# A change to a kernel

A Trainium2 kernel in raw Bass. Each change is traced through the code before it is run; then its result is given, and at the end why.

## The inputs

From the reference program:

~~~python
D_MODEL = 1024
BATCH = 1
SEQ = 256
DEPTH = 1
PLE_DIM = 256
EPS = 1e-6
LRU_WIDTH = 1024
LRU_BLOCKS = 8
LRU_BLOCK = LRU_WIDTH // LRU_BLOCKS
LRU_CONV = 4
LRU_C = 8.0
N_HEADS = 8
HEAD_DIM = 128
N_KV_HEADS = 2
GROUP = N_HEADS // N_KV_HEADS
ATTN_WIDTH = N_HEADS * HEAD_DIM
KV_WIDTH = N_KV_HEADS * HEAD_DIM
IDX_HEADS = 8
IDX_DIM = 64
TOPK_MAX = 256
Q_BLOCK = 128
N_BUCKETS = 32
MAX_DISTANCE = 128
D_FF = 3072
FFN_CONV = 3
IN_SPLITS = (LRU_WIDTH, LRU_WIDTH, ATTN_WIDTH, KV_WIDTH, KV_WIDTH,
             IDX_HEADS * IDX_DIM, IDX_DIM, IDX_HEADS, D_MODEL, D_MODEL)
IN_WIDTH = sum(IN_SPLITS)
CHUNK = 64
LEFT_CHUNKS = 8
BAND = (LEFT_CHUNKS + 1) * CHUNK
NEG = -1e30
A_HEADS = 8
A_HEAD_DIM = 64
A_WIDTH = A_HEADS * A_HEAD_DIM
REL_CLIP = 128
B_HEADS = 4
B_HEAD_DIM = 64
B_V_DIM = 2 * B_HEAD_DIM
B_QK_WIDTH = B_HEADS * 2 * B_HEAD_DIM
B_WIDTH = B_HEADS * B_V_DIM
T5_BUCKETS = 32
T5_MAX_DIST = 128
N_BRANCH = 2
D_FF_2 = 2816
_drawn_inputs = setup_inputs
def setup_inputs(seed=0):
    out = dict(first_inputs(seed))
    for name, value in second_inputs(seed + 1).items():
        if name != "x":
            out[name + "_2"] = value
    return out
def setup_inputs(seed=0):
    import zlib
    import numpy as np
    out = dict(_drawn_inputs(seed))
    spreads = {}
    factors = {'lru_conv_b': 3.221,
     'lru_ba': 64.0,
     'lru_bx': 40.198,
     'q_norm': 7.33,
     'k_norm': 8.0,
     'ffn_conv_b': 8.0,
     'ple_norm': 6.156,
     'ffn1_norm_2': 3.158,
     'b_gate_2': 8.0,
     'rel_bias_a_2': 22.392,
     'lambda_q2_2': 45.432,
     'lambda_k2_2': 200.0,
     'subln_g_2': 3.654,
     'ffn2_norm_2': 3.857,
     'lambda_k1_2': 2.898}
    for name, (base, spread) in spreads.items():
        noise = np.random.default_rng([zlib.crc32(name.encode()), seed]).standard_normal(out[name].shape)
        drawn = base * np.exp(spread * noise) if base else spread * noise
        out[name] = __import__('jax').numpy.asarray(drawn.astype(out[name].dtype))
    for name, factor in factors.items():
        out[name] = (out[name] * factor).astype(out[name].dtype)
    return out
~~~

## The kernel

This version passes the check below. Parts that the changes do not touch are left out, as marked.

~~~python
import math
from contextlib import ExitStack
import numpy as np
import concourse.bass as bass
from concourse import mybir
F32 = mybir.dt.float32
F32R = mybir.dt.float32r
ACT = mybir.ActivationFunctionType
ALU = mybir.AluOpType
AX = mybir.AxisListType.X
P = 128
T = 256
D = 1024
K = D // P
EPS = 1e-6
NEG = -1e30
# ... lines 17 to 23 left out
REL = 384
# ... lines 25 to 111 left out
def build(nc, A, onehots, out):
    with ExitStack() as ctx:
        def sb(name, shape, dt=F32):
            return ctx.enter_context(nc.sbuf_tensor(name, shape, dt))
        def sem(name):
            return ctx.enter_context(nc.semaphore(name))
# ... lines 118 to 127 left out
        page_y = sb("page_y", [P, K, T])
        page_q = sb("page_q", [P, K, T])
        bias8 = sb("bias8", [P, 8, T])
        bias4 = sb("bias4", [P, 4, T])
        vals = sb("vals", [P, 2048])
        logit = sb("logit", [P, 4, 512])
        turned = sb("turned", [P, 2, 512])
        mask = sb("mask", [P, 2, T])
        kt1 = sb("kt1", [P, 512])
        root = sb("root", [P, 512])
        pT = sb("pT", [P, 2, T])
        ident = sb("ident", [P, P])
        ones = sb("ones", [P, T])
        prm = sb("prm", [P, 256])
        cvec = sb("cvec", [P, 3, 8])
        gsub = sb("gsub", [P, 1])
        lam = sb("lam", [P, 8])
        wi_s = sb("wi_s", [P, 16])
        top8 = sb("top8", [P, 8])
        count = sb("count", [P, 2])
        nmax = sb("nmax", [P, 4, 4])
        esum = sb("esum", [P, 4, 4])
        eps = sb("eps", [P, 1])
# ... lines 151 to 157 stand in the diff
        score_bank = banks[3:5]
        turn_bank, o_bank, stat_bank = banks[5], banks[6], banks[7]
# ... lines 160 to 168 stand in the diff
        squares = page_y
        v1 = vals[:, 0:512]
        qidx = vals[:, 512:1536].rearrange("p (m t) -> p m t", m=4)
        kidx = vals[:, 1536:1792]
        decay = vals[:, 512:1536].rearrange("p (m t) -> p m t", m=4)
        va = vals[:, 0:1024]
        vb = vals[:, 1024:2048]
        lr, li, lsq = page_y[:, 0:4, :], page_y[:, 4:8, :], bias4
        prow = page_g[:, 0:len(PARAM_ROWS), 0:P]
        score, work, equal, running = page_y[:, 0:2, :], page_y[:, 2, :], page_y[:, 3, :], page_y[:, 4, :]
        chosen = page_y[:, 5, :]
        hot = logit[0:32, 0:2, :].rearrange("p a b -> p (a b)")[:, 0:2 * REL]
        rb32 = logit[0:32, 2, 0:8]
        t532 = logit[0:32, 2, 8:12]
        clip_table = turned[0:8, 1, 0:REL]
        lamv = logit[:, 3, 0:256].rearrange("p (v d) -> p v d", v=4)
        lamp = logit[:, 3, 256:384].rearrange("p (v d) -> p v d", v=2)
        ob_diag = page_y[:, 0:4, :].rearrange("p k t -> p (k t)")
        ptok = turned[:, 0, :].rearrange("p (i d) -> p i d", i=2)
        def param(name, r=0):
            c = COLUMN[name] + r
            return prm[:, c:c + 1] if isinstance(c, int) else prm[:, bass.ds(c, 1)]
# ... lines 191 to 197 left out
        read_a, read_d = sem("read_a"), sem("read_d")
        lo_done = sem("lo_done")
        late_lows = sem("late_lows")
        hi_done = sem("hi_done")
        consts = sem("consts")
# ... lines 203 to 209 stand in the diff
            sem("sq_done"), sem("stat_done"), sem("root_done"), sem("diag_done"), sem("inv_done"))
        xn_done, xh_done = sem("xn_done"), sem("xh_done")
        hsq, hstat, hroot, hdiag, hinv, hnorm = sem("hsq"), sem("hstat"), sem("hroot"), sem("hdiag"), sem("hinv"), sem("hnorm")
        s_done, relu_done, logit_done, exp_done, prob_done = sem("s_done"), sem("relu_done"), sem("logit_done"), sem("exp_done"), sem("prob_done")
        score_acc, masked, topk_done, mask_done = sem("score_acc"), sem("masked"), sem("topk_done"), sem("mask_done")
        tr_done, pt_done, o_done, oh_done, ol_done, ob_ready = (
            sem("tr_done"), sem("pt_done"), sem("o_done"), sem("oh_done"), sem("ol_done"), sem("ob_ready"))
        dve_seq, act_seq, pool_seq = sem("dve_seq"), sem("act_seq"), sem("pool_seq")
        tap_done, gelu_done, lru_y, yh_done = sem("tap_done"), sem("gelu_done"), sem("lru_y"), sem("yh_done")
        wi_turned, wi_ready, ki_twice = sem("wi_turned"), sem("wi_ready"), sem("ki_twice")
        ob_copied = sem("ob_copied")
        lru_exp, lru_sq, lru_m2, lru_mult, lru_h, lru_ix = (
            sem("lru_exp"), sem("lru_sq"), sem("lru_m2"), sem("lru_mult"), sem("lru_h"), sem("lru_ix"))
# ... lines 223 to 241 left out
        def _(sp):
            xin = A["x"][0].rearrange("(i p) d -> p i d", p=P)
            for h in range(2):
                for i in range(2):
                    sp.dma_start(xtok[:, i, h * 512:(h + 1) * 512], xin[:, i, h * 512:(h + 1) * 512]).then_inc(x_loaded[h], 16)
            def view(name):
                return A[name][0].rearrange("(k p) n -> p k n", p=P)
            def load(u, pieces, i3=0):
                if u >= RING:
                    sp.wait_ge(rest, u - RING + 1 + 3 * i3)
                transfers = pieces(raw[:, u % RING, :])
                for dst, src in transfers:
                    sp.dma_start(dst, src).then_inc(loaded[u % RING], LOADED // len(transfers))
# ... lines 255 to 259 left out
            def small_loads():
                for t, rows in enumerate(PARAM_ROWS[1:], 1):
                    r = 0
                    for name, n in rows:
                        a = A[name]
                        if len(a.shape) == 3:
                            a = a.rearrange("l j d -> l (j d)")
                        src = a.rearrange("l (r p) -> (l r) p", p=P) if len(a.shape) == 2 else a.rearrange("(r p) -> r p", p=P)
                        sp.dma_start(prow[r:r + n, t, :], src).then_inc(prm_loaded, 16)
                        r += n
                sp.dma_start(rb32, A["rel_bias"]).then_inc(misc_loaded, 16)
                with nc.allow_non_contiguous_dma(reason="128 elements"):
                    sp.dma_start(t532, A["t5_bias_2"].rearrange("h b -> b h")).then_inc(misc_loaded, 16)
                sp.dma_start(hot, onehots).then_inc(misc_loaded, 16)
                for v, name in enumerate(("lambda_q1_2", "lambda_k1_2", "lambda_q2_2", "lambda_k2_2")):
                    sp.dma_start(lamv[:, v, :], A[name].to_broadcast([P, 64])).then_inc(misc_loaded, 16)
# ... lines 276 to 281 stand in the diff
            load(U["KI"], ki_pieces)
            for m in range(2):
                load(U["QI"] + m, cols("w_in", 3584 + 256 * m))
            small_loads()
            for name, c0, n in (("K", 3072, 1), ("V", 3328, 1), ("Q", 2048, 4), ("LX0", 0, 1), ("LG0", 1024, 1),
                                ("LX1", 256, 1), ("LG1", 1280, 1), ("LX2", 512, 1), ("LG2", 1536, 1),
# ... lines 288 to 293 stand in the diff
                    return [(s[:, g], A[w][0, 4 * m:4 * m + 4].rearrange("n c d -> c n d"))
                            for g, w in enumerate(("lru_wa", "lru_wx"))]
                return pieces
            load(U["RI0"], gates(0))
# ... lines 298 to 306 stand in the diff
                wv = A[w][0].rearrange("(k p) (g n) -> p k g n", p=P, g=2)
                def pieces(i3, r):
                    def make(slot):
                        s = slot.rearrange("p (k g n) -> p k g n", k=K, g=2)
                        return [(s[:, :, g, :], wv[:, :, g, bass.ds((i3 * 3 + r) * P, P)]) for g in range(2)]
                    return make
                with sp.Fori(0, n_hidden // 3) as i:
# ... lines 314 to 317 left out
            def load_down(name, w, parts):
                wv = A[w][0].rearrange("(k p) n -> p k n", p=P)
                with sp.Fori(0, K) as c:
# ... lines 321 to 344 left out
            for h in range(2):
                for i in range(2):
# ... lines 347 to 356 stand in the diff
        def o_view(t):
            if t < 12:
# ... lines 359 to 366 left out
            nh = len(heads)
            src = (o_bank if t < 12 else ob_raw(t))[part, 0:nh * P].rearrange("p (n t) -> p n t", n=nh)
            return part, tiles, slice(i * P, i * P + P), src
        @block.scalar
        def _(act):
            def round_unit(u, i3=0):
# ... lines 373 to 376 left out
                act.activation(wh[:, u % RING, 0:w], raw[:, u % RING, 0:w], ACT.Copy).then_inc(rounded, 1)
            def group_done(g, i3=0):
                act.wait_ge(mm_done, g + 1 + 3 * i3)
            def evac(g, dst, src=None, func=ACT.Copy, **kw):
                group_done(g)
                act.activation(dst, lin[g % 3][:, :] if src is None else src, func, **kw).then_inc(read_a, 1)
            def square_x(event, value, k0, nk):
                act.wait_ge(event, value)
                act.activation(squares[:, k0:k0 + nk, :], x[:, k0:k0 + nk, :], ACT.Square).then_inc(sq_done, 1)
# ... lines 386 to 392 left out
            def norm_high(n):
                if n in UNSCALED:
                    act.wait_ge(inv_done, n + 1)
                    act.activation(root[:, T:2 * T], stat_bank[:, 0:T], ACT.Copy).then_inc(inv_copied, 1)
                for k in range(K):
                    act.wait_ge(xn_done, K * n + k + 1)
                    high, _, t0 = normed(n)
                    act.activation(high[:, t0 + k, :], squares[:, k, :], ACT.Copy).then_inc(xh_done, 1)
# ... lines 401 to 406 left out
            act.activation(prm[:, 0:8], score_bank[1][:, 0:8], ACT.Copy).then_inc(gain_ready, 1)
# ... lines 408 to 412 left out
            act.wait_ge(prm_turned, 1)
            c = COLUMN["lru_ba"]
# ... lines 415 to 448 stand in the diff
                    act.wait_ge(hdiag, n)
                act.activation(hrms[:, 0:w], bank[:, 0:w], ACT.Sqrt, bias=eps[:, :], scale=1.0 / P).then_inc(hroot, 1)
            def relu(n):
# ... lines 452 to 454 left out
                act.activation(logit[:, n % 2, :], score_bank[n % 2][:, :], ACT.Relu, scale=0.125).then_inc(relu_done, 1)
            def exps(a):
                i, heads = HEAD_GROUPS[a % 6]
                w = P * (i + 1)
                act.wait_ge(logit_done, a + 1)
                for n in range(len(heads)):
                    part = logit[:, a % 4, n * w:(n + 1) * w]
                    e = act.activation(part, part, ACT.Exp, bias=nmax[:, a % 4, n:n + 1], accum_out=esum[:, a % 4, n:n + 1])
                e.then_inc(exp_done, 1)
# ... lines 464 to 473 stand in the diff
                    act.wait_ge(o_done, t + 1)
                else:
                    act.wait_ge(hnorm, 6 if t == 12 else 7)
                act.activation(hh[part, tiles, tok], src, ACT.Copy).then_inc(oh_done, 1)
            def first_tap(m):
                g = group(U[f"LX{m}"])
                group_done(g)
                for s in range(2):
                    n = 2 * m + s
                    act.activation(conv[:, n, :], lin[g % 3][:, s * T:(s + 1) * T], ACT.Identity, bias=param("lru_conv_b", n),
                                   scale=param("lru_conv_w", 24 + n)).then_inc(tap_done, 1)
            def gate_raw(m):
                evac(group(U[f"LG{m}"]), lgate[:, 2 * m:2 * m + 2, :])
            round_unit(5)
            qk_raw(0, 3, kt1[:, :])
# ... lines 489 to 491 left out
            evac(4, v1)
            head_root(0, o_bank, 4)
# ... lines 494 to 505 stand in the diff
            head_root(4, o_bank, 4)
            round_unit(12)
# ... lines 508 to 514 left out
            act.activation(cvec[:, 2, :], cvec[:, 1, :], ACT.Copy, scale=-4.0).then_inc(act_seq, 1)
            act.activation(gsub[:, :], param("subln_g_2"), ACT.Copy, scale=-0.8).then_inc(act_seq, 1)
# ... lines 517 to 539 left out
            def lru_tanhs(b, blocks):
                if b == 1 and 0 in blocks:
                    act.wait_ge(lo_done, LO["Y0"] + 2)
                for n in blocks:
# ... lines 544 to 546 left out
                    act.activation(li[:, n, :], lin[g % 3][:, T:2 * T], ACT.Tanh, bias=param("lru_bx", 4 * b + n),
                                   scale=0.5).then_inc(read_a, 1)
            def lru_exps(b, between=None):
                act.wait_ge(read_a, READ_BY["A"][group(U[f"RI{b}"]) + 4])
# ... lines 551 to 559 left out
                act.activation(lsq[:, :, :], decay, ACT.Square).then_inc(lru_sq, 1)
            def lru_root(b):
                act.wait_ge(lru_m2, b + 1)
                act.activation(lr, lr, ACT.Sqrt, scale=-0.25).then_inc(lru_mult, 1)
            def y_high(b):
                act.wait_ge(lru_y, b + 1)
                act.activation(hh[:, 8 + 4 * b:12 + 4 * b, :], li, ACT.Copy).then_inc(yh_done, 1)
            lru_tanhs(0, (0, 1))
            round_unit(19)
            lru_tanhs(0, (2, 3))
            act.wait_ge(act_seq, 3)
# ... lines 571 to 578 stand in the diff
                    act.wait_ge(s_done, 12)
                if m == 3:
                    y_high(0)
                evac(group(U["GA"] + m), page_q[:, 2 * m:2 * m + 2, :], func=ACT.Tanh, scale=0.5)
# ... lines 583 to 589 left out
                elif m == 1:
                    act.wait_ge(read_a, READ_BY["A"][group(U["LG3"]) + 1])
# ... lines 592 to 599 left out
            for m in range(4):
                if m:
                    round_unit(25 + m)
                if m == 0:
                    act.wait_ge(lru_ix, 2)
# ... lines 605 to 611 stand in the diff
            def merged_high(n, page):
                for m in range(4):
                    act.wait_ge(merged_done, 4 * n + m + 1)
                    act.activation(xh[:, 2 * m:2 * m + 2, :], page[:, 2 * m:2 * m + 2, :], ACT.Copy).then_inc(xh_done, 1)
            def unscaled_high(n, k0, nk):
                for k in range(k0, k0 + nk):
                    high, _, t0 = unscaled(n)
                    act.activation(high[:, t0 + k, :], x[:, k, :], ACT.Copy, scale=param(NORMS[n], k)).then_inc(ux_high, 1)
# ... lines 620 to 635 left out
                last_tiles(n, last_add, 1 if name == "WO" else 2, read_d, READ_BY["D"][group(U[name] + 3) + 1])
# ... lines 637 to 641 left out
            def ffn_up(name, func, n_hidden, n):
                def one(r, i, more=True, first=None):
                    u = U[name] + r
                    conv_too = func == ACT.Gelu_apprx_tanh
                    if first is None:
                        group_done(group(u), i)
                        src = lin[group(u) % 3][:, 0:T]
                    else:
                        act.wait_ge(scaled, first)
                        src = page_q[:, 2 * r, :]
# ... lines 652 to 657 left out
                    if conv_too:
                        act.wait_ge(taps, 2 * (r + 1) + 6 * i)
                        src = page_x[:, r % 3, :]
                    act.activation(page_x[:, 3 + r % 3, :], src, func).then_inc(act_done, 1)
# ... lines 662 to 670 left out
            def ffn_down(name, n):
                preload(ACT.Sqrt)
                def square(c, i2, xc, slot):
                    act.wait_ge(read_d, READ_BY["D"][group(U[name]) + 3 * c + 3] + i2)
                    if n in UNSCALED:
                        at = c + i2
                        out_tile = xh[:, at:at + 1, :] if isinstance(at, int) else xh[:, bass.ds(at, 1), :]
                        act.activation(out_tile, xc, ACT.Copy, scale=param(NORMS[n], at)).then_inc(ux_high, 1)
                    act.activation(squares[:, slot:slot + 1, :], xc, ACT.Square).then_inc(sq_done, 1)
# ... lines 680 to 709 left out
            for s, signal in ((0, gate_half), (1, read_a)):
                act.activation(page_x[:, 6 + s, :], lin[g % 3][:, s * T:(s + 1) * T], ACT.Sigmoid).then_inc(signal, 1)
# ... lines 712 to 721 left out
            for e in range(20):
# ... lines 723 to 727 left out
                bank = lin[g % 3]
                if e < 2:
                    pass
                elif e < 4:
                    evac(g, page_q[:, 2 * e:2 * e + 2, :])
                elif e < 6 or e in (10, 11):
                    evac(g, (va_in if e < 6 else vb_in)[:, :, 256 * m:256 * m + 256], bank[:, :].rearrange("p (i d) -> p i d", i=2))
# ... lines 735 to 741 stand in the diff
                    act.activation(page[:, r, :], bank[:, 0:T], ACT.Tanh, bias=param("b_gate_2", 2 * (e - 12)), scale=0.5)
                    act.activation(page[:, r + 1, :], bank[:, T:2 * T], ACT.Tanh, bias=param("b_gate_2", 2 * (e - 12) + 1),
                                   scale=0.5).then_inc(read_a, 1)
# ... lines 745 to 749 left out
                for t in MIX2[e].get("O", ()):
                    if t >= 12:
# ... lines 752 to 754 left out
                        act.activation(ob_raw(t, True), o_bank[:, 0:w], ACT.Square).then_inc(hsq, 1)
                        act.activation(ob_raw(t), o_bank[:, 0:w], ACT.Copy).then_inc(ob_copied, 1)
# ... lines 757 to 774 left out
            for f in range(4):
                act.wait_ge(fin_turned, f + 1)
                h, i = f // 2, f % 2
                act.activation(xtok[:, i, h * 512:(h + 1) * 512], fin_banks[f][:, :], ACT.Copy, scale=rms[:, i:i + 1]).then_inc(fin_copied, 1)
        @block.gpsimd
        def _(pool):
            pool.memset(ident[:, :], 0.0).then_inc(pool_seq, 1)
            pool.memset(ones[:, :], 1.0).then_inc(consts, 1)
            pool.memset(eps[:, :], EPS).then_inc(consts, 1)
            pool.memset(clip_table, 0.0).then_inc(consts, 1)
            pool.wait_ge(pool_seq, 1)
            pool.affine_select(out=ident[:, :], in_=ident[:, :], compare_op=ALU.not_equal, fill=1.0, base=0,
                               pattern=[[-1, P]], channel_multiplier=1).then_inc(consts, 1)
# ... lines 788 to 791 left out
                    pool.tensor_tensor(low[:, t0 + k, :], squares[:, k, :], high[:, t0 + k, :].bitcast(F32), ALU.subtract).then_inc(lo_done, 1)
            split_norm(0, "N0")
# ... lines 794 to 806 stand in the diff
                seq[0] += 1
                pool.wait_ge(hi_done, seq[0])
                pool.tensor_tensor(low, src, high.bitcast(F32), ALU.subtract).then_inc(lo_done, 1)
            for m in range(4):
                pool.wait_ge(read_d, READ_BY["D"][group(U[f"LX{m}"]) + 1])
# ... lines 812 to 823 left out
            def split_hidden(name, n_hidden):
                base = seq[0]
                def one(r, i):
                    j = r + 3 * i if isinstance(i, int) else None
                    pool.wait_ge(read_d, READ_BY["D"][group(U[name]) + r + 1] + 3 * i)
# ... lines 829 to 832 left out
                    src = prod[:, r % 3:r % 3 + 1, :]
                    pool.tensor_copy(high, src).then_inc(hi_done, 1)
                    pool.wait_ge(hi_done, base + r + 1 + 3 * i)
                    pool.tensor_tensor(low, src, high.bitcast(F32), ALU.subtract).then_inc(lo_done, 1)
# ... lines 837 to 875 left out
        def _(dve):
# ... lines 877 to 950 left out
            def add_scores(n):
# ... lines 952 to 954 left out
                for m, h in enumerate(heads):
                    src, s = logit[:, n % 2, m * w:(m + 1) * w], score[:, i, 0:w]
# ... lines 957 to 975 left out
            def find_top(i, rounds):
                w = P * (i + 1)
                for r in rounds:
                    src = score[:, i, 0:w] if r == 0 else work[:, 0:w]
# ... lines 980 to 1025 left out
            def logits(a):
                i, heads = HEAD_GROUPS[a % 6]
                nh, w = len(heads), P * (i + 1)
# ... lines 1029 to 1033 left out
                dst = logit[:, a % 4, :].rearrange("p (n k) -> p n k", n=nh)
# ... lines 1035 to 1044 left out
            def probs(a):
                i, heads = HEAD_GROUPS[a % 6]
                nh, w = len(heads), P * (i + 1)
                dst = logit[:, a % 4, :].rearrange("p (n k) -> p n k", n=nh)
# ... lines 1049 to 1061 left out
            def o_low(t):
                part, tiles, tok, src = o_view(t)
# ... lines 1064 to 1066 left out
            def conv4(m):
# ... lines 1068 to 1070 left out
                for j in (2, 1, 0):
                    for s in range(2):
                        n, lag = 2 * m + s, 3 - j
                        dst = conv[:, n, lag:T]
# ... lines 1075 to 1078 left out
                        if lag == 3 and s == 1:
                            ins.then_inc(read_d, 1)
# ... lines 1081 to 1088 left out
            dve.wait_ge(bias_in[0], 16)
# ... lines 1090 to 1107 left out
            def lru_input(b, between=None):
                dve.wait_ge(read_a, READ_BY["A"][group(U[f"RI{b}"]) + 4])
                dve.scalar_tensor_tensor(out=li, in0=li, scalar=1.0, in1=conv[:, 4 * b:4 * b + 4, :], op0=ALU.add,
                                         op1=ALU.mult).then_inc(lru_ix, 1)
# ... lines 1112 to 1114 left out
                dve.scalar_tensor_tensor(out=lr, in0=lsq[:, :, :], scalar=1.0, in1=lr, op0=ALU.add, op1=ALU.mult).then_inc(lru_m2, 1)
            def lru_scan(b):
                dve.wait_ge(lru_mult, b + 1)
                dve.wait_ge(lru_ix, b + 1)
                need(mark(dve.tensor_tensor(li, li, lr, ALU.mult)))
                for n in range(4):
                    dve.tensor_tensor_scan(lr[:, n, :], decay[:, n, :], li[:, n, :], 0.0, ALU.mult, ALU.add).then_inc(lru_h, 1)
            def lru_output(b):
                dve.wait_ge(lru_h, 4 * b + 4)
                dve.wait_ge(gelu_done, 2 * b + 2)
# ... lines 1125 to 1131 stand in the diff
            lru_scan(0)
            rest_unit(21)
            o_low(5)
# ... lines 1135 to 1137 left out
            lru_input(1, 25)
            rest_unit(26)
            rest_unit(27)
# ... lines 1141 to 1148 stand in the diff
                part = page[:, 2 * m:2 * m + 2, :].rearrange("p a t -> p (a t)")
                dve.scalar_tensor_tensor(out=part, in0=part, scalar=1.0, in1=lin[g % 3][:, :], op0=ALU.add,
                                         op1=ALU.mult).then_inc(read_d, 1)
            def merge(m, page, name):
                dve.wait_ge(read_d, READ_BY["D"][group(U[name]) + m + 1])
# ... lines 1154 to 1158 left out
            for m in range(4):
                rest_unit(U["YA"] + m + 2)
                gated("YA", m, page_q)
                merge(m, page_q, "YA")
            def add_out(name, n):
                for m in range(4):
                    u = U[name] + m
                    dve.wait_ge(mm_done, group(u) + 1)
                    bank = lin[group(u) % 3]
                    if m < 3:
                        part = x[:, 2 * m:2 * m + 2, :].rearrange("p a t -> p (a t)")
                        dve.scalar_tensor_tensor(out=part, in0=bank[:, :], scalar=0.5, in1=part, op0=ALU.mult,
                                                 op1=ALU.add).then_inc(read_d, 1)
                        rest_unit(u + 2)
                        unscaled_low(n, 2 * m, 2)
                    else:
                        for s, signal in ((0, last_add), (1, read_d)):
                            part = x[:, 6 + s, :]
                            dve.scalar_tensor_tensor(out=part, in0=bank[:, s * T:(s + 1) * T], scalar=0.5, in1=part,
                                                     op0=ALU.mult, op1=ALU.add).then_inc(signal, 1)
            add_out("WO", 1)
            norm_behind(1, U["UP1"])
            def ffn_up(name, n_hidden, acts, lows, with_conv, n):
                def one(r, i, more=True, first=False):
                    u = U[name] + r
                    bank = lin[group(u) % 3]
                    gate, up = bank[:, 0:T], bank[:, T:2 * T]
                    j = r if isinstance(i, int) else i * 3 + r
                    if first:
# ... lines 1188 to 1190 left out
                        dve.tensor_tensor(both, bank[:, :].rearrange("p (s t) -> p s t", s=2),
                                          root[:, T:2 * T].unsqueeze(1).to_broadcast([P, 2, T]), ALU.mult).then_inc(scaled, 1)
                        gate, up = page_q[:, 2 * r, :], page_q[:, 2 * r + 1, :]
                    if with_conv:
                        dve.wait_ge(last_tap, r + 1 + 3 * i)
                        c = page_x[:, r % 3, :]
                        for lag in (1, 2):
                            if lag == 2:
                                dve.wait_ge(taps, 2 * r + 1 + 6 * i)
                            dve.scalar_tensor_tensor(out=c[:, lag:T], in0=gate[:, 0:T - lag], scalar=param("ffn_conv_w", j + 24 * (2 - lag)),
                                                     in1=c[:, lag:T], op0=ALU.mult, op1=ALU.add).then_inc(taps, 1)
# ... lines 1202 to 1205 left out
                    dve.tensor_tensor(prod[:, r % 3, :], up, page_x[:, 3 + r % 3, :], ALU.mult).then_inc(read_d, 1)
# ... lines 1207 to 1214 left out
            def ffn_down(name, scale, n=0):
                g = group(U[name])
                def add(bank, xc):
                    dve.scalar_tensor_tensor(out=xc, in0=bank, scalar=scale, in1=xc, op0=ALU.mult, op1=ALU.add).then_inc(read_d, 1)
                with dve.Fori(0, 3) as c2:
                    for s in range(2):
# ... lines 1221 to 1223 left out
                        at = bass.ds(c2 * 2 + s, 1)
                        add(down[s][:, 0:T], x[:, at, :].rearrange("p a t -> p (a t)"))
                        if n in UNSCALED:
                            dve.wait_ge(ux_high, 8 * UNSCALED[n][0] + s + 1 + c2 * 2)
                            dve.scalar_tensor_tensor(out=xl[:, at, :], in0=x[:, at, :], scalar=param(NORMS[n], c2 * 2 + s),
                                                     in1=xh[:, at, :].bitcast(F32), op0=ALU.mult, op1=ALU.subtract).then_inc(ux_low, 1)
# ... lines 1230 to 1235 left out
                    if n in UNSCALED and c == 6:
                        unscaled_low(n, 6, 1)
# ... lines 1238 to 1243 stand in the diff
            rest_unit(U["PR"] + 2)
            for m in range(4):
                part, pr = page_x[:, 2 * m:2 * m + 2, :], page_g[:, 2 * m:2 * m + 2, :]
                for n, (a, b) in enumerate(((0, 2),) if m < 3 else ((0, 1), (1, 2))):
                    if m == 3 and n == 0:
                        dve.wait_ge(gate_half, 1)
                    else:
                        dve.wait_ge(read_a, READ_BY["A"][group(U["PG"] + m) + 1])
                    at = 2 * (m + n)
                    dve.tensor_tensor(part[:, a:b], part[:, a:b], pr[:, a:b], ALU.mult).then_inc(ple_mul, 1)
# ... lines 1254 to 1261 left out
            ffn_down("DN2", 0.5, 4)
            norm_behind(4, U["QA"])
# ... lines 1264 to 1271 stand in the diff
                if e:
                    rest_unit(U["QA"] + e + 2)
# ... lines 1274 to 1282 left out
            dve.wait_ge(read_a, READ_BY["A"][group(U["BA"])])
            for e in range(4):
                if e:
                    rest_unit(U["BA"] + e + 2)
                if e == 1:
                    head_norm(5, page_q[:, 0:2, :].rearrange("p a t -> p (a t)"), gsub[:, :], stat_bank)
# ... lines 1289 to 1300 left out
            for k in range(K):
                dve.wait_ge(read_d, READ_BY["D"][group(U["DN3"])] + k + 1)
                dve.tensor_scalar(page_g[:, k, :], x[:, k, :], param("final_norm_2", k), None, ALU.mult).then_inc(xn_done, 1)
# ... lines 1304 to 1306 left out
        def _(pe):
# ... lines 1308 to 1313 left out
            def bank_free(g):
                if g >= 3 and LAST_READER[g - 3] != "-":
                    e = LAST_READER[g - 3]
                    pe.wait_ge(read_a if e == "A" else read_d, READ_BY[e][g - 2])
# ... lines 1318 to 1425 left out
            def spread_inv(n):
                pe.wait_ge(diag_done, n + 1)
                mm(stat_bank[:, 0:T], ones[:, 0:P], root[:, 0:T], start=True, stop=True).then_inc(inv_done, 1)
# ... lines 1429 to 1434 left out
            def head_spread(n, diagonals, bank=stat_bank):
# ... lines 1436 to 1438 left out
                mm(bank[:, :], ones[:, 0:P], diagonals, start=True, stop=True).then_inc(hinv, 1)
            def qk_stat(n):
                pe.wait_ge(hsq, n + 1)
# ... lines 1442 to 1457 left out
            pe.transpose(score_bank[1][:, 0:8], prow[0:8, 0, :], ident[0:8, 0:8]).then_inc(gain_turned, 1)
# ... lines 1459 to 1469 left out
            for k in range(K):
                low_ready(0, k)
                ins = mm(lin[0][0:72, 0:T], wh[:, 0, k * 72:k * 72 + 72], xl[:, k, :], start=False, stop=(k == K - 1))
            ins.then_inc(mm_done, 1)
            pe.wait_ge(prm_loaded, 16 * sum(len(r) for r in PARAM_ROWS[1:]))
            for t in range(1, len(PARAM_ROWS)):
                a, b = PARAM_START[t], PARAM_START[t + 1]
                ins = pe.transpose(score_bank[0][:, a:b], prow[0:b - a, t, :], ident[0:b - a, 0:b - a])
            ins.then_inc(prm_turned, 1)
            pe.wait_ge(misc_loaded, 16 * 7)
            mm(turn_bank[0:8, 0:REL], rb32, hot[:, 0:REL], start=True, stop=True).then_inc(tab_mm, 1)
            mm(o_bank[0:4, 0:REL], t532, hot[:, REL:2 * REL], start=True, stop=True).then_inc(tab_mm, 1)
            pe.wait_ge(p_loaded, 16)
            pe.wait_ge(gain_ready, 1)
            for kk in range(2):
                for i in range(2):
                    ins = pe.transpose(score_bank[1][:, kk * T + i * P:kk * T + (i + 1) * P], ptok[:, i, kk * P:(kk + 1) * P], ident[:, :])
            ins.then_inc(p_turned, 1)
            pe.wait_ge(read_a, 1)
            for i in range(2):
                ins = pe.transpose(stat_bank[:, 8 * i:8 * i + 8], kidx[64:72, i * P:(i + 1) * P], ident[64:72, 64:72])
            ins.then_inc(wi_turned, 1)
            pair(1)
            pair(2)
            def score_free(n):
                if 2 <= n < 8:
                    pe.wait_ge(relu_done, n - 1)
                elif n >= 8:
                    pe.wait_ge(logit_done, n - 7)
# ... lines 1499 to 1516 left out
            def turn(t):
                pe.wait_ge(prob_done, t + 1 if t < 12 else 2 * (t - 12) + 14)
                if t:
                    pe.wait_ge(pt_done, t)
# ... lines 1521 to 1524 left out
            def values(t):
                part, _, _, _ = o_view(t)
                i, heads = HEAD_GROUPS[t % 6] if t < 12 else DIFF_TILES[t - 12]
                pe.wait_ge(pt_done, t + 1)
# ... lines 1529 to 1773 left out
~~~

## The check

Each version is built for the chip and then run in the instruction-level simulator with its race detector on. The run must end, and the outputs must be finite and agree with the reference within bounds. A version can fail by a data race, a semaphore race, a deadlock, NaN or inf, wrong values, a read of memory that it has not written, or a refusal by the build. The simulator fills memory that was never written with NaN and refuses most reads of bytes that still belong to an earlier tile.

## Change 1, to the kernel above

~~~diff
--- before.py
+++ after.py
@@ -151,7 +151,7 @@
         scrap = sb("scrap", [P, 1])
         rms = sb("rms", [P, 2])
         hrms = sb("hrms", [P, 8])
-        table = sb("table", [8, REL])
+        table = sb("table", [8, 2, REL])
         banks = [ctx.enter_context(nc.psum_tensor(f"bank{i}", [P, 512], F32)) for i in range(8)]
         lin = banks[0:3]
         down = banks[3:5]
@@ -160,9 +160,9 @@
         sum_banks = (stat_bank, o_bank)
         turned_x = (banks[0], banks[3], banks[2], banks[1])
         fin_banks = [banks[0], banks[1], banks[2], banks[5]]
-        table1 = nc.dram_tensor("table1", (8, P, REL), F32).ap()
-        table2 = nc.dram_tensor("table2", (8, P, REL), F32).ap()
-        table3 = nc.dram_tensor("table3", (4, P, REL), F32).ap()
+        table1 = nc.dram_tensor("table1", (8, REL), F32).ap()
+        table2 = nc.dram_tensor("table2", (8, REL), F32).ap()
+        table3 = nc.dram_tensor("table3", (4, REL), F32).ap()
         xtok = page_x[:, :, :].rearrange("p k t -> p (k t)").rearrange("p (i d) -> p i d", i=2)
         conv, gate_b = page_x, page_x
         lgate, prod = page_g, page_g
@@ -203,7 +203,8 @@
         x_turned, x_copied = sem("x_turned"), sem("x_copied")
         prm_turned, prm_ready = sem("prm_turned"), sem("prm_ready")
         p_turned, p_ready = sem("p_turned"), sem("p_ready")
-        tab_mm, tab_sb, tab_out, clip_loaded, clip_ready = sem("tab_mm"), sem("tab_sb"), sem("tab_out"), sem("clip_loaded"), sem("clip_ready")
+        tab_mm, tab_sb, clip_loaded, clip_ready = sem("tab_mm"), sem("tab_sb"), sem("clip_loaded"), sem("clip_ready")
+        table_out = [sem(f"table_out{i}") for i in range(3)]
         bias_in = [sem(f"bias_in{i}") for i in range(3)]
         bias_masked = sem("bias_masked")
         sq_done, stat_done, root_done, diag_done, inv_done = (
@@ -276,6 +277,8 @@
                 sp.dma_start(ptok, A["p"][0, 0].rearrange("(i q) d -> q i d", q=P)).then_inc(p_loaded, 16)
                 sp.wait_ge(consts, CONSTS)
                 sp.dma_start(clip_table[:, 127:383], A["rel_bias_a_2"][0, :, 0:256]).then_inc(clip_loaded, 16)
+            def shifted(tab, nh):
+                return bass.AP(tab.tensor, tab.offset, [[1, P], [REL, nh], [1, T]])
             w_in = view("w_in")
             def ki_pieces(slot):
                 return [(slot[:, 0:K * 72].rearrange("p (k n) -> p k n", k=K), w_in[:, :, 4096:4168])]
@@ -288,6 +291,11 @@
                                 ("LX3", 768, 1), ("LG3", 1792, 1)):
                 for m in range(n):
                     load(U[name] + m, cols("w_in", c0 + 256 * m))
+                if name == "V":
+                    sp.wait_ge(table_out[0], 16)
+                    sp.dma_start(bias8[:, :, :], shifted(table1, 8)).then_inc(bias_in[0], 16)
+                    sp.wait_ge(clip_ready, 1)
+                    sp.dma_start(table2, clip_table).then_inc(table_out[1], 16)
             def gates(m):
                 def pieces(slot):
                     s = slot[:, 0:1024].rearrange("p (g n d) -> p g n d", g=2, n=4)
@@ -298,9 +306,16 @@
             for m in range(4):
                 load(U["GA"] + m, cols("w_in", 4168 + 256 * m))
             load(U["RI1"], gates(1))
+            sp.wait_ge(table_out[1], 16)
+            sp.wait_ge(logit_done, 6)
+            sp.dma_start(bias8[:, :, :], shifted(table2, 8)).then_inc(bias_in[1], 16)
             for m in range(4):
                 load(U["GB"] + m, cols("w_in", 5192 + 256 * m))
             for name, w in (("YB", "w_attn_br"), ("YA", "w_lru_br"), ("WO", "w_out")):
+                if name == "WO":
+                    sp.wait_ge(table_out[2], 16)
+                    sp.wait_ge(lru_m2, 2)
+                    sp.dma_start(bias4[:, :, :], shifted(table3, 4)).then_inc(bias_in[2], 16)
                 for m in range(4):
                     load(U[name] + m, cols(w, 256 * m))
             def load_up(name, w, n_hidden):
@@ -347,10 +362,14 @@
                     sp.wait_ge(fin_copied, 2 * h + i + 1)
                     sp.dma_start(o[:, i, h * 512:(h + 1) * 512], xtok[:, i, h * 512:(h + 1) * 512]).then_inc(stored, 16)
             sp.wait_ge(stored, 64)
-        def shifted(tab, nh):
-            return bass.AP(tab.tensor, tab.offset + 127, [[REL - 1, P], [P * REL, nh], [1, T]])
-        def per_query(row):
-            return row.unsqueeze(1).to_broadcast([row.shape[0], P, REL])
+        def backwards(view):
+            ap = [list(d) for d in view.ap]
+            step, n = ap[-1]
+            return bass.AP(view.tensor, view.offset + (P - 1) * step, ap[:-1] + [[P * step, n // P], [-step, P]])
+        def by_half(view):
+            ap = [list(d) for d in view.ap]
+            step, n = ap[-1]
+            return bass.AP(view.tensor, view.offset, ap[:-1] + [[P * step, n // P], [step, P]])
         def ob_raw(t, squared=False):
             c = (0, 512, 768)[t - 12] + 1024 * squared
             return page_q[:, :, :].rearrange("p k t -> p (k t)")[:, c:c + (512, 256, 256)[t - 12]]
@@ -415,34 +434,32 @@
             act.activation(prm[:, 8:c], score_bank[0][:, 8:c], ACT.Copy)
             act.activation(prm[:, c:PARAM_START[4]], score_bank[0][:, c:PARAM_START[4]], ACT.Copy, scale=0.5).then_inc(prm_ready, 1)
             group_done(0)
-            act.activation(kidx[0:72, :], lin[0][0:72, 0:T], ACT.Copy).then_inc(read_a, 1)
+            act.activation(kidx[0:64, :], lin[0][0:64, 0:T], ACT.Copy)
+            act.activation(by_half(kidx[64:72, :]), backwards(lin[0][64:72, 0:T]), ACT.Copy).then_inc(read_a, 1)
+            act.wait_ge(read_a, 1)
+            act.dma_start(kidx[64:128, :], kidx[0:64, :]).then_inc(ki_twice, 16)
             act.wait_ge(tab_mm, 1)
-            act.activation(table[:, :], turn_bank[0:8, 0:REL], ACT.Copy).then_inc(tab_sb, 1)
-            act.wait_ge(tab_sb, 1)
-            act.dma_start(table1, per_query(table[:, :])).then_inc(tab_out, 16)
+            act.activation(table[:, 0, :], turn_bank[0:8, 0:REL], ACT.Copy).then_inc(tab_sb, 1)
+            act.wait_ge(tab_mm, 2)
+            act.activation(table[0:4, 1, :], o_bank[0:4, 0:REL], ACT.Copy).then_inc(tab_sb, 1)
+            act.wait_ge(tab_sb, 2)
+            act.dma_start(table1, table[:, 0, :]).then_inc(table_out[0], 16)
+            act.dma_start(table3, table[0:4, 1, :]).then_inc(table_out[2], 16)
             act.wait_ge(p_turned, 1)
             act.activation(pT[:, :, :], score_bank[1][:, :], ACT.Copy).then_inc(p_ready, 1)
             act.wait_ge(wi_turned, 1)
             act.activation(wi_s[:, :], stat_bank[:, 0:16], ACT.Copy, scale=8 ** -0.5).then_inc(wi_ready, 1)
-            act.dma_start(kidx[64:128, :], kidx[0:64, :]).then_inc(ki_twice, 16)
             round_unit(3)
-            evac(1, qidx[:, 0:2, :])
-            act.wait_ge(tab_out, 16)
-            act.dma_start(bias8[:, :, :], shifted(table1, 8)).then_inc(bias_in[0], 16)
-            act.wait_ge(tab_mm, 2)
-            act.activation(table[0:4, :], o_bank[0:4, 0:REL], ACT.Copy).then_inc(tab_sb, 1)
-            act.wait_ge(tab_sb, 2)
-            act.dma_start(table3, per_query(table[0:4, :])).then_inc(tab_out, 16)
-            act.wait_ge(clip_ready, 1)
-            act.dma_start(table2, per_query(clip_table)).then_inc(tab_out, 16)
+            evac(1, by_half(vals[:, 512:1024]), backwards(lin[1][:, :]))
             round_unit(4)
-            evac(2, qidx[:, 2:4, :])
+            evac(2, by_half(vals[:, 1024:1536]), backwards(lin[2][:, :]))
             def qk_raw(n, g, dst):
                 group_done(g)
                 if n >= 2:
                     act.wait_ge(hstat, n - 1)
-                act.activation(logit[:, 2 + n % 2, :], lin[g % 3][:, :], ACT.Square).then_inc(hsq, 1)
-                evac(g, dst)
+                src = backwards(lin[g % 3][:, :]) if n else by_half(lin[g % 3][:, :])
+                act.activation(by_half(logit[:, 2 + n % 2, :]), src, ACT.Square).then_inc(hsq, 1)
+                evac(g, by_half(dst), src)
             def head_root(n, bank, w):
                 act.wait_ge(hstat, n + 1)
                 if n:
@@ -464,10 +481,10 @@
             def copy_turned(t):
                 act.wait_ge(tr_done, t + 1)
                 if t == 1:
-                    act.wait_ge(tab_out, 48)
+                    act.wait_ge(table_out[1], 16)
                 if t >= 2:
                     act.wait_ge(o_done, t - 1)
-                act.activation(turned[:, t % 2, :], turn_bank[:, :], ACT.Copy).then_inc(pt_done, 1)
+                act.activation(by_half(turned[:, t % 2, :]), backwards(turn_bank[:, :]), ACT.Copy).then_inc(pt_done, 1)
             def o_high(t):
                 part, tiles, tok, src = o_view(t)
                 if t < 12:
@@ -494,12 +511,12 @@
             relu(2)
             relu(3)
             round_unit(7)
-            qk_raw(1, 5, page_q[:, 0:2, :])
+            qk_raw(1, 5, page_q[:, 0:2, :].rearrange("p a t -> p (a t)"))
             relu(4)
             relu(5)
             for n in (2, 3, 4):
                 round_unit(6 + n)
-                qk_raw(n, 4 + n, page_q[:, 2 * n - 2:2 * n, :])
+                qk_raw(n, 4 + n, page_q[:, 2 * n - 2:2 * n, :].rearrange("p a t -> p (a t)"))
                 head_root(n - 1, o_bank, 4)
             round_unit(11)
             first_tap(0)
@@ -571,8 +588,6 @@
             copy_turned(4)
             o_high(3)
             lru_exps(0)
-            act.wait_ge(tab_out, 48)
-            act.dma_start(bias8[:, :, :], shifted(table2, 8)).then_inc(bias_in[1], 16)
             for m in range(4):
                 round_unit(20 + m)
                 if m == 0:
@@ -605,7 +620,6 @@
                 evac(group(U["GB"] + m), gate_b[:, 2 * m:2 * m + 2, :], func=ACT.Tanh, scale=0.5)
                 if m == 1:
                     lru_root(1)
-                    act.dma_start(bias4[:, :, :], shifted(table3, 4)).then_inc(bias_in[2], 16)
             y_high(1)
             for u in range(U["YB"], U["WO"]):
                 round_unit(u + 2)
@@ -735,7 +749,11 @@
                 elif e < 10:
                     if e == 6:
                         act.wait_ge(lo_done, LO["N4"] + POOL_LOWS)
-                    evac(g, page_y[:, 2 * (e - 6):2 * (e - 6) + 2, :])
+                    dst = page_y[:, 2 * (e - 6):2 * (e - 6) + 2, :].rearrange("p a t -> p (a t)")
+                    if e < 8:
+                        evac(g, by_half(dst), backwards(bank[:, :]))
+                    else:
+                        evac(g, dst)
                 else:
                     page, r = (page_g, 2 * (e - 12)) if e < 16 else (page_x, 2 * (e - 16))
                     group_done(g)
@@ -794,13 +812,13 @@
             for i in range(2):
                 pool.wait_ge(score_acc, (8, 16)[i])
                 d = score[:, i, i * P:i * P + P]
-                pool.affine_select(out=d, in_=d, compare_op=ALU.is_ge, fill=NEG, base=0,
-                                   pattern=[[-1, P]], channel_multiplier=1).then_inc(masked, 1)
+                pool.affine_select(out=d, in_=d, compare_op=ALU.is_ge, fill=NEG, base=P - 1,
+                                   pattern=[[-1, P]], channel_multiplier=-1).then_inc(masked, 1)
             for i in range(2):
                 pool.wait_ge(topk_done, i + 1)
                 d = mask[:, i, i * P:i * P + P]
-                pool.affine_select(out=d, in_=d, compare_op=ALU.is_ge, fill=NEG, base=0,
-                                   pattern=[[-1, P]], channel_multiplier=1).then_inc(mask_done, 1)
+                pool.affine_select(out=d, in_=d, compare_op=ALU.is_ge, fill=NEG, base=P - 1,
+                                   pattern=[[-1, P]], channel_multiplier=-1).then_inc(mask_done, 1)
             seq = [0]
             def split(high, low, src):
                 pool.tensor_copy(high, src).then_inc(hi_done, 1)
@@ -1125,7 +1143,7 @@
                 dve.tensor_tensor(li, lr, lgate[:, 4 * b:4 * b + 4, :], ALU.mult).then_inc(lru_y, 1)
             def mask_bias(n, tile):
                 dve.wait_ge(bias_in[n], 16)
-                dve.memset(tile[0:64, :, 192:256], NEG).then_inc(bias_masked, 1)
+                dve.memset(tile[64:128, :, 192:256], NEG).then_inc(bias_masked, 1)
             lru_input(0)
             rest_unit(20)
             o_low(4)
@@ -1141,8 +1159,6 @@
             lru_scan(1)
             lru_output(1)
             rest_unit(28)
-            mask_bias(1, bias8)
-            mask_bias(2, bias4)
             def gated(name, m, page):
                 g = group(U[name]) + m
                 dve.wait_ge(mm_done, g + 1)
@@ -1238,6 +1254,8 @@
                 if name == "DN1":
                     rest_half(U[name] + 25, 0, early_half)
             ffn_up("UP1", H1, 0, "H1", True, 1)
+            mask_bias(1, bias8)
+            mask_bias(2, bias4)
             ffn_down("DN1", 1.0)
             normalize(2)
             rest_half(U["PG"], 1, rest)
@@ -1264,8 +1282,10 @@
             for e in range(2):
                 g = group(U["QA"]) + e
                 dve.wait_ge(mm_done, g + 1)
-                dve.tensor_tensor(page_q[:, 2 * e:2 * e + 2, :], lin[g % 3][:, :].rearrange("p (s t) -> p s t", s=2),
-                                  root[:, T:2 * T].unsqueeze(1).to_broadcast([P, 2, T]), ALU.mult).then_inc(read_d, 1)
+                for s in range(2):
+                    ins = dve.tensor_tensor(by_half(page_q[:, 2 * e + s, :]), backwards(lin[g % 3][:, s * T:(s + 1) * T]),
+                                            backwards(root[:, T:2 * T]), ALU.mult)
+                ins.then_inc(read_d, 1)
             dve.wait_ge(bias_masked, 2)
             dve.wait_ge(act_seq, 4)
             for e in range(20):
~~~

### Trace

1. Hunks in diff order.
 - `table` becomes [8, 2, REL].
 - `table1/2/3` in DRAM lose the P replication.
 - `tab_out` is split into `table_out[0..2]`.
 - SP gains `shifted`, the bias8 (tables 1 and 2) and bias4 (table 3) loads, and the store of table2.
 - `backwards` and `by_half` are new views.
 - ACT: kidx is evacuated in two parts; the `ki_twice` DMA moves up; both table copies and stores are regrouped; qidx, q and `turned` are written through reversed views.
 - The old ACT bias DMAs go.
 - `evac` for e 6..9 is split into reversed and plain.
 - Pool's four selects use base 127 and multiplier -1.
 - `mask_bias` writes partitions 64:128 and is called after UP1.
 - QA scaling on DVE becomes two reversed ops per e.

2. Table geometry. The old source was `tab.offset + 127, [[REL - 1, P], ...]`, so partition p read table[127 - p + t]. The new one is `[[1, P], [REL, nh], [1, T]]`, giving table[p + t]. The largest index is 127 + 255 = 382 < 384, and the last head of eight ends at 7·384 + 382 = 3070 < 3072. Partition p now stands for query 127 - p. The old mask rows 0:64 are queries 0..63, which now sit at partitions 127..64, matching `tile[64:128, :, 192:256]`. Closed.

3. Reversed views. For [P, 512] with step 1, `backwards` starts at 127 with dims [128, 4], [-1, 128]: it reads 127..0, then 255..128, and so on to 511..384. All lies inside the row; dim 0 still steps one row, as the Trainium skill's SBUF page demands. The destination `by_half` is [128, 4], [1, 128], the same shape. ACT reads PSUM and writes fp32 SBUF; DVE in QA has one PSUM input and one SBUF input. The Trainium skill mentions step ±1 for VectorE and states no bar for ScalarE; the element count is unchanged.

4. Is the reversal undone? Score partitions come from q columns. `qk_raw` reverses n = 1..4 only; n = 0 (K) uses `by_half` on both sides. Squares in `logit` are reversed with the same src, so head norms match their columns. In `copy_turned` the 128-wide transposed blocks are reversed back, so values see natural query order. Pool's predicate is 127 - p - j ≥ 0, that is j ≤ query. QA multiplies reversed data by reversed `root`. QB (e 6, 7) is reversed and KB (e 8, 9) is not. The indexer's weights in rows 64:72 are reversed along tokens, as are the qidx columns. Closed.

5. SP waits. After V (unit 4) SP waits `table_out[0]` ≥ 16. The store follows `tab_mm` 1 and 2, which need `misc_loaded` 16·7 (rb32, t532, hot, four lambdas) from `small_loads`, issued before. `clip_ready` was formerly awaited by ACT before `round_unit(4)`, so it cannot need a unit that SP has yet to load. `logit_done` ≥ 6 is awaited after RI1 (unit 22); DVE does `o_low(4)` right after `rest_unit(20)` and `o_low(5)` right after `rest_unit(21)`, so logits 5 belongs earlier. `lru_m2` ≥ 2 is awaited before WO (unit 35); it comes in `lru_input(1, 25)`. No cycle.

6. Bias memory. The bias8 overwrite waits for logits 0..5. bias4 aliases `lsq`; its last printed reader is the `lru_m2` instruction, which is awaited. `clip_table` lies in `turned[0:8, 1]`; the store must end before `copy_turned(1)`, which waits `table_out[1]` ≥ 16. `mask_bias` still waits `bias_in[n]`, and `bias_masked` still reaches 2 before QA's attention. Each `table_out` has one DMA. Closed.

7. The kidx block. The new ACT lines are `act.activation(kidx[0:64, :], ...)`, then `act.activation(by_half(kidx[64:72, :]), ...).then_inc(read_a, 1)`, then `act.wait_ge(read_a, 1)` and `act.dma_start(kidx[64:128, :], kidx[0:64, :]).then_inc(ki_twice, 16)`. ACT is strict FIFO, so read_a = 1 covers both evacuations, and the DMA's source is ready.
 The destination, partitions 64..127, contains rows 64..71, which have just received the indexer weights. Who reads those? PE does: `pe.wait_ge(read_a, 1)`, then `pe.transpose(stat_bank[:, 8 * i:8 * i + 8], kidx[64:72, i * P:(i + 1) * P], ...)` for i = 0, 1, ending in `wi_turned` = 1.

8. Does anything make the DMA wait for that reader? In the old code the DMA stood after `act.wait_ge(wi_turned, 1)` and the `wi_s` copy. The move puts it before that wait, and before `tab_mm` and `p_turned`. Its only guard is read_a ≥ 1, the same value that releases the PE read. Neither `ki_twice` nor any other wait stands between PE's read_a wait and the transposes; an order in that direction would in any case make PE read the wrong rows.
 PE reaches the transposes after `prm_turned`, two table matmuls, `p_loaded`, `gain_ready` and four transposes, none ordered before this DMA. So the DMA's write of kidx[64:72] and PE's read of it are unordered on every schedule. If the DMA lands first, the weights are replaced by ki rows 0..7, giving wrong `wi_s` as well.

9. Could the write be held back by the `wi_turned` wait that still follows on ACT? No: it comes later in ACT's program, after the DMA is issued. The DMA engines themselves do not wait on semaphores, as the Trainium skill's DMA page says; waits belong to the issuing sequencer before dispatch. The suspicion holds.

10. Remaining places. `table[0:4, 1, :]` is read from o_bank after `tab_mm` 2, and `tab_sb` ≥ 2 precedes both stores. The second QA op alone increments `read_d`, after the first on the same FIFO, so that count is unchanged. Nothing else fails on the printed lines.

11. Ranking. The kidx overwrite against the PE transposes is certain, early, and seen by a race detector regardless of timing. Wrong indexer weights would be its consequence, met only after the race is reported. The forecast is a data race in SBUF on kidx[64:72].

Verdict before the run: it fails with a data race (chance of passing: 3 in 100).

### Result

The version failed with a data race.

~~~text
RaceCondition: Single-core race (core 0)
READ(vals) without proper synchronization with prior op WRITE(vals) that updates ki_twice to 16, but this READ only waited on ki_twice >= 0. The prior op is SDMA packets on HWDGE queue of Activation (qActDynamicHW) engines 0,1,2,3,4,5,6,7,8,9,10,11,12,13,14,15 (#1 on engine 0).
Prior Instruction I-553 : ACT DMACopy wait:S[read_a]>=1 out=[dt.float32@vals_set+132608:[[2048, 64], [1, 256]]] in=[dt.float32@vals_set+1536:[[2048, 64], [1, 256]]] queue=qActDynamicHW mode=Copy oob_is_err=True cce_op=AluOpType.bypass single_packet=False ant_dge_precooked=False  update:S[ki_twice]+=16
Current Instruction I-3988 :  PE Matmult wait:S[read_a]>=1 out=[dt.float32@bank7_set:[[512, 128], [1, 8]]] in=[dt.float32@ident_set+8256:[[128, 8], [1, 8]], dt.float32@vals_set+132608:[[2048, 8], [1, 128]]] start_tensor_calc=True stop_tensor_calc=True is_transpose=True tile_size=(32, 128) tile_position=(64, 0) 
~~~

## Trying a fix

Step 8 of the trace found this: the prior write, I-553, is the kidx copy that raises `ki_twice` to 16; the current read, PE's I-3988, is a transpose of kidx[64:72]. Both wait only for `read_a` >= 1. The copy must again follow `wi_turned`.

~~~diff
--- before.py
+++ after.py
@@ -437,6 +437,4 @@
             act.activation(kidx[0:64, :], lin[0][0:64, 0:T], ACT.Copy)
             act.activation(by_half(kidx[64:72, :]), backwards(lin[0][64:72, 0:T]), ACT.Copy).then_inc(read_a, 1)
-            act.wait_ge(read_a, 1)
-            act.dma_start(kidx[64:128, :], kidx[0:64, :]).then_inc(ki_twice, 16)
             act.wait_ge(tab_mm, 1)
             act.activation(table[:, 0, :], turn_bank[0:8, 0:REL], ACT.Copy).then_inc(tab_sb, 1)
@@ -450,4 +448,5 @@
             act.wait_ge(wi_turned, 1)
             act.activation(wi_s[:, :], stat_bank[:, 0:16], ACT.Copy, scale=8 ** -0.5).then_inc(wi_ready, 1)
+            act.dma_start(kidx[64:128, :], kidx[0:64, :]).then_inc(ki_twice, 16)
             round_unit(3)
             evac(1, by_half(vals[:, 512:1024]), backwards(lin[1][:, :]))
~~~

`wi_turned` comes from the last transpose, so both reads precede the copy; PE's own `read_a` wait carries the order from both kidx evacuations to it. The place is the one that passed before the change, so no new wait cycle arises. The remaining risk is a second fault that the early race hid: the reversed views, the moved bias loads, or a left-out reader of them. The retrace of the printed lines shows none, so a pass is likely. Chance of passing: 86 in 100.

The patched version passed the check.

The pass confirms the cause and, in the simulator, the rest of the change; the patched version was not run on a chip. The patch cures the fault: both transposes end before the DMA is issued. It gives up the early issue of that DMA, which again follows the `table1` store and the `wi_s` copy, and now the `table3` store as well. A place just after `act.wait_ge(wi_turned, 1)`, ahead of that copy, would give the same order.

## Why change 1 failed

An overwrite must be ordered after every read of the old contents of the bytes it covers; a count that only tells that the bytes were written releases reader and overwriter alike. The rule comes from the code and the message. Before the change, `act.wait_ge(wi_turned, 1)` stood in front of the DMA. In the changed code no wait puts PE's reads before the DMA, so a chip has the hazard too: if the DMA lands first, the weights become key rows 0..7.

The trace in hindsight. The forecast was right, by the right cause; steps 7 and 8 decided it.

Step 1 has a slip: "qidx, q and `turned` are written through reversed views". The written views are `by_half`, step 1; the reversed views are the sources, `backwards(...)`. Step 3 has it right. Step 8 also overstates: of the things PE passes first, it says "none ordered before this DMA", but ACT signals `gain_ready` and passes `act.wait_ge(prm_turned, 1)` earlier in its program than the DMA. Both precede PE's read of the weights, so they do not order that read against the DMA, and the conclusion stands.

The failing run does not settle steps 4 to 6 by itself. The patched version keeps the reversal, table and bias hunks and passed the check, which closes those doubts as far as the simulator goes. Step 5's place for logits 5 and step 4's naming of e 6 to 9 as QB and KB rested on left-out lines. The trace named no second independent fault, and the run showed none.

To carry over. When a DMA is moved above a wait, list every reader of the old contents of the whole destination range, including rows written for another purpose just before, and check that a remaining wait or other guaranteed order still places each such read before the overwrite.
